# A change to a kernel

A Trainium2 kernel in raw Bass for eight cores. Each change is traced through the code before it is run; then its result is given, and at the end why.

## The inputs

From the reference program:

~~~python
D_MODEL = 1024
BATCH = 8
SEQ = 2048
DEPTH = 2
DEC_BATCH = 32
DEC_SEQ = 32
PAST_LEN = 1024
CHUNK = 64
LEFT_CHUNKS = 8
BAND = (LEFT_CHUNKS + 1) * CHUNK
Q_BLOCK = 128
HEAD_DIM = 64
A_HEADS = D_MODEL // (2 * HEAD_DIM)
B_HEADS = D_MODEL // HEAD_DIM
D_FF = 4 * D_MODEL
REL_CLIP = 128
ROPE_THETA = 10000.0
EPS = 1e-6
NEG_INF = -1e30
N_A = DEPTH // 2
N_B = DEPTH - N_A
def setup_inputs(seed: int = 0) -> dict:
    key = jax.random.key(seed)
    ks = jax.random.split(key, 20)
    f32 = jnp.float32
    lb = min(LEFT_CHUNKS * CHUNK, PAST_LEN)
    def nrm(k, shape, scale):
        return jax.random.normal(k, shape, f32) * scale
    return {
        "x_prompt": nrm(ks[0], (BATCH, SEQ, D_MODEL), 1.0),
        "x_sample": nrm(ks[1], (DEC_BATCH, DEC_SEQ, D_MODEL), 1.0),
        "cache_a_k": nrm(ks[2], (N_A, DEC_BATCH, PAST_LEN, A_HEADS, 2 * HEAD_DIM), 1.0),
        "cache_a_v": nrm(ks[3], (N_A, DEC_BATCH, PAST_LEN, A_HEADS, 2 * HEAD_DIM), 1.0),
        "cache_b_k": nrm(ks[4], (DEC_BATCH, lb, B_HEADS, HEAD_DIM), 1.0),
        "cache_b_v": nrm(ks[5], (DEC_BATCH, lb, B_HEADS, HEAD_DIM), 1.0),
        "g_attn": 1.0 + nrm(ks[6], (DEPTH, D_MODEL), 0.02),
        "w_a_qkv": nrm(ks[7], (N_A, D_MODEL, 3 * D_MODEL), D_MODEL ** -0.5),
        "a_lambda": nrm(ks[8], (N_A, 4, HEAD_DIM), 0.1),
        "a_subln": 1.0 + nrm(ks[9], (N_A, 2 * HEAD_DIM), 0.02),
        "w_a_o": nrm(ks[10], (N_A, D_MODEL, D_MODEL), D_MODEL ** -0.5),
        "g_kv": 1.0 + nrm(ks[11], (D_MODEL,), 0.02),
        "w_kv": nrm(ks[12], (D_MODEL, 2 * D_MODEL), D_MODEL ** -0.5),
        "w_b_q": nrm(ks[13], (N_B, D_MODEL, D_MODEL), D_MODEL ** -0.5),
        "b_rel": nrm(ks[14], (N_B, B_HEADS, 2 * REL_CLIP + 1), 0.5),
        "w_b_o": nrm(ks[15], (N_B, D_MODEL, D_MODEL), D_MODEL ** -0.5),
        "g_mlp": 1.0 + nrm(ks[16], (DEPTH, D_MODEL), 0.02),
        "w_ff1": nrm(ks[17], (DEPTH, D_MODEL, D_FF), D_MODEL ** -0.5),
        "w_ff2": nrm(ks[18], (DEPTH, D_FF, D_MODEL), 0.5 * D_FF ** -0.5),
        "g_final": 1.0 + nrm(ks[19], (D_MODEL,), 0.02),
    }
~~~

## The kernel

This version passes the check below. Parts that the changes do not touch are left out, as marked.

~~~python
import math
from collections import defaultdict
from contextlib import ExitStack
import numpy as np
import concourse.bass as bass
import concourse.mybir as mybir
from concourse.bass_utils import run_bass_kernel_spmd
F32 = mybir.dt.float32
BF16 = mybir.dt.bfloat16
AF = mybir.ActivationFunctionType
ALU = mybir.AluOpType
AX = mybir.AxisListType
D = 1024
SEQ = 2048
NT = 17
NTOK = NT * 128
# ... lines 17 to 26 left out
M_B = M_A + 34816
M_S = M_B + 34816
M_1 = M_S + 6848
M_2 = M_1 + 17600
M_3 = M_2 + 16448
M_4 = M_3 + 17408
BLOCKS = [(0, 512), (512, 512), (1024, 512), (1536, 512), (2048, 128)]
class Sig:
    def __init__(self, sem, step=1):
        self.sem = sem
        self.step = step
        self.total = 0
        self.base = 0
    def up(self):
        self.total += self.step
        return self.sem, self.step
    def at(self, k):
        return self.base + k * self.step
    def next_phase(self):
        self.base = self.total
def plan_a0():
    steps = []
    for j in range(8):
# ... lines 50 to 56 stand in the diff
    last = {}
    for g in range(count):
        last[9 * (g // ns) + steps[g % ns]["j"]] = g
    need = {}
    for u in range(8):
        for k in range(9):
            g = max(-1, u * ns + (k * (k + 1) // 2 + k if k < 8 else 36) - 7)
            need[g] = max(need.get(g, 0), 136 * u + min(16 * (k + 1), 136))
    weight = [2.5 if steps[g % ns]["first"] else 1.0 for g in range(count)]
    whole = sum(weight[:count - 24])
    mark = {-5: 16, -4: 32, -3: 40, -2: 48}
    m, w = 48, 0.0
    for g in range(-1, count):
        w += weight[g] if g >= 0 else 0.0
        m = max(m, need.get(g, 0), min(total, round(60 + (total - 60) * w / whole)))
        mark[g] = m
    for g in range(count - 2, -1, -1):
        mark[g] = max(mark[g], mark[g + 1] - 7)
    ends = [136 * (q // 9) + min(16 * (q % 9 + 1), 136) for q in range(72)]
    pairs, done = defaultdict(list), defaultdict(list)
    for q, x in enumerate(ends):
        pairs[min(g for g in mark if mark[g] >= x)].append(q)
    for f, g in last.items():
        done[g].append(f)
    return steps, ns, count, last, mark, pairs, done
A0_STEPS, A0_NS, A0_G, A0_LAST, A0_MARK, A0_PAIRS, A0_DONE = plan_a0()
# ... lines 83 to 100 left out
        for n, st in enumerate(steps):
# ... lines 102 to 126 left out
A1_STEPS, A1_NS, A1_G, A1_LAST, A1_MARK, A1_UNITS, A1_DONE, A1_BIASED = plan_a1()
def build_nc():
# ... lines 129 to 142 left out
    wao_d = din("w_a_o", [D, D])
# ... lines 144 to 153 left out
    cs_d = din("c_cs", [128, NT, 64])
# ... lines 155 to 162 left out
    with ExitStack() as es:
# ... lines 164 to 176 left out
        h = place("h", M_H, [128, NT, D], F32)
        A = place("A", M_A, [128, 8, NTOK], BF16)
        B = place("B", M_B, [128, 8, NTOK], BF16)
        cs = place("cs", M_S, [128, NT, 64], F32)
# ... lines 181 to 185 left out
        ss = place("ss", M_S + 6400, [128, NT], F32)
        rstd = place("rstd", M_S + 6496, [128, NT], F32)
# ... lines 188 to 194 left out
        PS_O = psum("pso", [128, 4, 512], F32)
# ... lines 196 to 199 left out
        def obank(k):
            return PS_O[:, k, :]
        cs_in, ident_in, pat_in, lamb_in, gsub_in = dsig("cs_in"), dsig("ident_in"), dsig("pat_in"), dsig("lamb_in"), dsig("gsub_in")
        x_in = [dsig("x_in%d" % t) for t in range(NT)]
# ... lines 204 to 206 left out
        w_in = [dsig("w_in%d" % i) for i in range(4)]
# ... lines 208 to 211 left out
        kst_done, vst_done, v_done, zero_done = sig("kst_done"), sig("vst_done"), sig("v_done"), sig("zero_done")
# ... lines 213 to 246 left out
            e.scalar_tensor_tensor(xn[ROW_SLOT[k]][:], h[:, t, :], rstd[:, t:t + 1], g[:], ALU.mult, ALU.mult).then_inc(*row_done.up())
        def sp_row(e, k, t):
            e.wait_ge(row_done.sem, k + 1)
            e.dma_start_transpose(out=A[:, :, t * 128:(t + 1) * 128], in_=xn[ROW_SLOT[k]][:]).then_inc(*row_in[ROW_SLOT[k]].up())
        def pool_load_w(e, dst, src2d, into):
            v = src2d.rearrange("(k p) n -> p k n", p=128)
            for i in range(4):
                e.dma_start(out=dst[:, i * 2:(i + 1) * 2, :], in_=v[:, i * 2:(i + 1) * 2, :]).then_inc(*into.up())
        def turn_queries(e, t):
            pt = obank(t % 2).bitcast(BF16)
            e.wait_ge(qrot_done.sem, t + 1)
            if t >= 2:
                e.wait_ge(b_done.sem, t - 1)
            for kc in range(8):
                ins = e.transpose(pt[:, kc * 128:(kc + 1) * 128], qr[t % 2][:, kc * 128:(kc + 1) * 128], ident[:])
            ins.then_inc(*qt_done.up())
        def phase_q0(block, load_w, grow, xn, junk, Wq, tcq, tsq, qr, lamb, lamt):
            r4 = "p (g c f) -> p g c f"
            @block.sync
            def _(e):
                def load_x(t):
                    e.dma_start(out=h[:, t, :], in_=x_d[t * 128:(t + 1) * 128, :]).then_inc(*x_in[t].up())
                e.dma_start(out=lamb[:], in_=alam_d.partition_broadcast(128)).then_inc(*lamb_in.up())
# ... lines 270 to 279 stand in the diff
            def _(e):
                e.dma_start(out=ident[:], in_=ident_d).then_inc(*ident_in.up())
                pool_load_w(e, Wq, wqkv_d[:, 0:D], w_in[0])
                e.dma_start(out=mkl[:], in_=mkl_d).then_inc(*pat_in.up())
                e.dma_start(out=mkr[:], in_=mkr_d).then_inc(*pat_in.up())
                e.wait_ge(w_in[0].sem, w_in[0].at(4))
                load_w(e, 0)
                load_w(e, 1)
                for t in range(NT):
                    tc, ts, dst = [x[t % 2][:].rearrange(r4, c=2, f=32) for x in (tcq, tsq, qr)]
                    e.wait_ge(qprod_done.sem, qprod_done.at(2 * t + 2))
                    if t >= 2:
                        e.wait_ge(qt_done.sem, qt_done.at(t - 1))
                    e.tensor_tensor(dst[:, :, 0, :], tc[:, :, 0, :], ts[:, :, 1, :], ALU.subtract)
                    e.tensor_tensor(dst[:, :, 1, :], tc[:, :, 1, :], ts[:, :, 0, :], ALU.add).then_inc(*qrot_done.up())
            @block.vector
            def _(e):
                def norm(t):
                    dve_reciprocal(e, t)
                    if t == 0:
                        e.wait_ge(grow_in.sem, grow_in.at(1))
                    if t >= 2:
                        e.wait_ge(xt_done.sem, xt_done.at(t - 1))
# ... lines 303 to 324 left out
                for t in range(NT + 2):
                    if t < NT:
# ... lines 327 to 334 left out
            def _(e):
# ... lines 336 to 338 left out
                for t in range(NT + 4):
                    if t < NT:
# ... lines 341 to 345 left out
                    if 1 <= t <= NT:
# ... lines 347 to 354 left out
            def _(e):
                def turn_rows(t):
                    pt = obank(2 + t % 2).bitcast(BF16)
# ... lines 358 to 360 left out
                    for kc in range(8):
                        ins = e.transpose(pt[:, kc * 128:(kc + 1) * 128], xn[t % 2][:, kc * 128:(kc + 1) * 128], ident[:])
                    ins.then_inc(*xt_done.up())
                def project(t):
                    if t == 0:
                        e.wait_ge(w_in[0].sem, w_in[0].at(4))
# ... lines 367 to 375 left out
                for t in range(NT + 1):
                    if t < NT:
# ... lines 378 to 383 left out
        def phase_q1(block, Wq, G, T16):
            nq = 8 * len(BLOCKS)
            @block.sync
            def _(e):
                for t in range(NT):
# ... lines 389 to 402 left out
            def _(e):
                e.wait_ge(gwa_in.sem, gwa_in.at(0))
                for t in range(NT):
                    dve_row(e, 34 + t, t, growa)
            @block.scalar
            def _(e):
                for n_ in range(nq):
                    (c0, n), c = BLOCKS[n_ // 8], n_ % 8
                    e.wait_ge(q_done.sem, q_done.at(n_ + 1))
                    e.activation(out=B[:, c, c0:c0 + n], in_=obank(n_ % 4)[:, 0:n], func=AF.Copy).then_inc(*b_done.up())
            @block.tensor
            def _(e):
                e.wait_ge(w_in[1].sem, w_in[1].at(0))
                e.wait_ge(relu_done.sem, relu_done.at(0))
                for n_ in range(nq):
                    (c0, n), c = BLOCKS[n_ // 8], n_ % 8
                    if c == 0:
                        for t in range(c0 // 128, (c0 + n) // 128):
# ... lines 421 to 423 left out
                    for kc in range(8):
                        ins = e.matmul(obank(n_ % 4)[:, 0:n], Wq[:, kc, c * 128:(c + 1) * 128], A[:, kc, c0:c0 + n],
# ... lines 426 to 428 left out
        def phase_a0(block, load_w, KT, Vx, PT, W, CK, CV, OC, SQ, ON, TC, TS, KST, VST, K16, Wo):
            def pair_cols(k):
                return (k * 256, 256) if k < 8 else (SEQ, 128)
            def f_kv(q):
                return PS_O[:, 2 + q % 2, :]
            @block.sync
            def _(e):
                def pair_out(q):
                    v, k = q // 9, q % 9
                    c0, n = pair_cols(k)
                    e.wait_ge(k16_done.sem, k16_done.at(q + 1))
                    e.dma_start_transpose(out=KT[v % 2][:, c0:c0 + n].rearrange("p (i t) -> p i t", t=128), in_=K16[q % 2][:, 0:n]).then_inc(*kt_in[q % 2].up())
                    e.wait_ge(krot_done.sem, krot_done.at(q + 1))
                    e.dma_start(out=ak_d[c0:c0 + n, v * 128:(v + 1) * 128].rearrange("(i p) d -> p i d", p=128),
                                in_=KST[q % 2][:, 0:n].rearrange("p (i d) -> p i d", d=128)).then_inc(*kout[q % 2].up())
                    e.wait_ge(vst_done.sem, vst_done.at(q + 1))
                    e.dma_start(out=av_d[c0:c0 + n, v * 128:(v + 1) * 128].rearrange("(i p) d -> p i d", p=128),
                                in_=VST[q % 2][:, 0:n].rearrange("p (i d) -> p i d", d=128)).then_inc(*vout[q % 2].up())
                def block_out(f):
                    c0, n = pair_cols(f % 9)
                    e.wait_ge(on_done.sem, on_done.at(f + 1))
                    e.dma_start_transpose(out=B[:, f // 9, c0:c0 + n].rearrange("p (i t) -> p i t", t=128),
                                          in_=ON[f % 3][:, 0:n // 128, :].rearrange("p i d -> p (i d)")).then_inc(*bt_in[f % 3].up())
                for g in range(-5, A0_G + 5):
# ... lines 453 to 456 left out
                    if g == A0_G - 18:
# ... lines 458 to 460 left out
            def _(e):
                def load_cache(u, x):
                    if u and x == 0:
                        e.wait_ge(pv_done.sem, pv_done.at(A0_NS * u))
                    e.dma_start(out=CK[:, x, :], in_=cakt_d[u][:, x, :]).then_inc(*ck_in[0].up())
                    e.dma_start(out=CV[:, x, :, :], in_=cavx_d[u][:, x, :, :]).then_inc(*cv_in[0].up())
                def rotate(q):
                    c0, n = pair_cols(q % 9)
                    tc, ts, dst = [x[q % 2][:, 0:n].rearrange("p (g c f) -> p g c f", c=2, f=32) for x in (TC, TS, KST)]
# ... lines 470 to 472 left out
                    e.tensor_tensor(dst[:, :, 0, :], tc[:, :, 0, :], ts[:, :, 1, :], ALU.subtract)
                    e.tensor_tensor(dst[:, :, 1, :], tc[:, :, 1, :], ts[:, :, 0, :], ALU.add).then_inc(*krot_done.up())
# ... lines 475 to 478 left out
                def values16(q):
                    v, k = q // 9, q % 9
                    c0, n = pair_cols(k)
                    e.wait_ge(vst_done.sem, vst_done.at(q + 1))
                    if v >= 2:
                        e.wait_ge(pv_done.sem, pv_done.at(A0_NS * (v - 1)))
                    e.tensor_copy(Vx[v % 2][:, 2 * k:2 * k + n // 128, 0:128], VST[q % 2][:, 0:n].rearrange("p (i d) -> p i d", d=128)).then_inc(*v_done.up())
                def squares(f):
                    n = 2 if f % 9 < 8 else 1
                    e.wait_ge(diff_done.sem, diff_done.at(4 * f + 4))
                    if f:
                        e.wait_ge(sum_done.sem, sum_done.at(f))
                    e.tensor_tensor(SQ[:, 0:n, :], OC[f % 3][:, 0:n, 0:129], OC[f % 3][:, 0:n, 0:129], ALU.mult).then_inc(*square_done.up())
                def power(f):
                    e.wait_ge(sum_done.sem, sum_done.at(f + 1))
                    e.tensor_tensor(S4[f % 2][:, 6:8], S4[f % 2][:, 4:6], half[:], ALU.pow).then_inc(*pow_done.up())
                for g in range(-5, A0_G + 5):
                    for q in A0_PAIRS[g]:
                        rotate(q)
                    for f in A0_DONE[g - 1]:
                        squares(f)
                    for f in A0_DONE[g - 2]:
                        power(f)
                    for q in A0_PAIRS[g]:
# ... lines 503 to 517 stand in the diff
                    c0, n = pair_cols(q % 9)
                    m, t0 = n // 128, 2 * (q % 9)
                    e.wait_ge(kv_done.sem, kv_done.at(q + 1))
                    if q >= 2:
                        e.wait_ge(krot_done.sem, krot_done.at(q - 1))
                    src = f_kv(q)[:, 0:n].rearrange("p (i g f) -> p i g f", i=m, f=32)
                    cosb = cs[:, t0:t0 + m, 0:32].unsqueeze(2).broadcast_to([128, m, 4, 32])
                    sinb = cs[:, t0:t0 + m, 32:64].unsqueeze(2).broadcast_to([128, m, 4, 32])
                    e.tensor_tensor(TC[q % 2][:, 0:n].rearrange("p (i g f) -> p i g f", i=m, f=32), src, cosb, ALU.mult).then_inc(*kprod_done.up())
                    e.tensor_tensor(TS[q % 2][:, 0:n].rearrange("p (i g f) -> p i g f", i=m, f=32), src, sinb, ALU.mult).then_inc(*kprod_done.up())
                    if q >= 2:
                        e.wait_ge(v_done.sem, v_done.at(q - 1))
                        e.wait_ge(vout[q % 2].sem, vout[q % 2].at(q // 2))
                    e.tensor_copy(VST[q % 2][:, 0:n], f_kv(q)[:, 256:256 + n]).then_inc(*vst_done.up())
                def differ(f):
                    n = 2 if f % 9 < 8 else 1
                    oc, s4 = OC[f % 3], S4[f % 2]
                    e.wait_ge(fin_act.sem, fin_act.at(f + 1))
                    if f >= 2:
                        e.wait_ge(on_done.sem, on_done.at(f - 1))
                    e.reciprocal(s4[:, 0:n], oc[:, 0:n, 257]).then_inc(*diff_done.up())
                    e.wait_ge(diff_done.sem, diff_done.at(4 * f + 1))
                    e.scalar_tensor_tensor(s4[:, 2:2 + n], oc[:, 0:n, 128], neglam[:, 0:1], s4[:, 0:n], ALU.mult, ALU.mult).then_inc(*diff_done.up())
# ... lines 541 to 560 left out
                e.memset(half[:], -0.5).then_inc(*zero_done.up())
                for i in range(2):
                    e.memset(Vx[i][:, :, 128:129], 1.0).then_inc(*zero_done.up())
                e.wait_ge(zero_done.sem, zero_done.at(3))
                for g in range(-5, A0_G + 5):
# ... lines 566 to 574 left out
            def _(e):
                def take_block(f):
# ... lines 577 to 580 left out
                    e.activation(out=OC[f % 3][:, 0:n, :], in_=PS_O[:, 0:n, 0:258], func=AF.Copy).then_inc(*fin_act.up())
                for g in range(A0_G):
                    st = A0_STEPS[g % A0_NS]
# ... lines 584 to 592 left out
            def _(e):
# ... lines 594 to 615 left out
                def scores(g):
                    u, st = g // A0_NS, A0_STEPS[g % A0_NS]
                    s, kt = PS_S[g % 2], KT[u % 2]
                    if st["kind"] == "keys":
                        if st["i"] == st["j"]:
                            need_keys(9 * u + st["i"])
                        if g >= 2:
                            e.wait_ge(exp_done.sem, exp_done.at(g - 1))
                        for b in range(2):
                            kb, q0 = 2 * st["i"] + b, st["j"] * 256
                            n = 128 if st["diag"] and b else 256
                            q0 += 256 - n
                            for a in range(2):
                                ins = e.matmul(s[:, a, b * 256:b * 256 + n], kt[64 * a:64 * a + 64, kb * 128:(kb + 1) * 128],
                                               B[64 * a:64 * a + 64, u, q0:q0 + n], start=True, stop=not st["diag"])
                            if st["diag"]:
                                for a in range(2):
                                    ins = e.matmul(s[:, a, b * 256:b * 256 + 64], mkl[64 * a:64 * a + 64, 0, :], mkr[64 * a:64 * a + 64, 0, 0:64],
                                                   start=False, stop=True)
                    elif st["kind"] == "new":
                        need_keys(9 * u + 8)
                        e.wait_ge(exp_done.sem, exp_done.at(g - 1))
                        for a in range(2):
                            e.matmul(s[:, a, 0:128], kt[64 * a:64 * a + 64, SEQ:SEQ + 128], B[64 * a:64 * a + 64, u, SEQ:SEQ + 128], start=True, stop=False)
                        for a in range(2):
                            ins = e.matmul(s[:, a, 0:128], mkl[64 * a:64 * a + 64, 1, :], mkr[64 * a:64 * a + 64, 1, :], start=False, stop=True)
# ... lines 642 to 653 stand in the diff
                    u, st = g // A0_NS, A0_STEPS[g % A0_NS]
                    f, pt, vx = 9 * u + st["j"], PT[g % 3], Vx[u % 2]
                    e.wait_ge(exp_done.sem, exp_done.at(g + 1))
                    if st["first"] and f:
                        e.wait_ge(fin_act.sem, fin_act.at(f))
                    if st["kind"] == "keys":
                        if st["i"] == st["j"]:
                            e.wait_ge(v_done.sem, v_done.at(9 * u + st["i"] + 1))
                        for i in range(2):
                            for b in range(2):
                                if st["diag"] and b > i:
                                    continue
                                c = b * 256 + (i * 128 if not (st["diag"] and b) else 0)
                                for a in range(2):
                                    ins = e.matmul(PS_O[:, i, a * 129:a * 129 + 129], pt[:, a, c:c + 128], vx[:, 2 * st["i"] + b, :],
                                                   start=(st["first"] and b == 0 and a == 0), stop=(st["diag"] and b == i), skip_group_check=True)
                    elif st["kind"] == "new":
                        e.wait_ge(v_done.sem, v_done.at(9 * u + 9))
                        for a in range(2):
# ... lines 673 to 684 stand in the diff
                e.wait_ge(a_done.sem, a_done.at(0))
                for g in range(-5, 0):
                    fill(g)
                    if g < -3:
                        turn_queries(e, g + 20)
                e.wait_ge(qprod_done.sem, qprod_done.at(0))
                e.wait_ge(b_done.sem, b_done.at(0))
                scores(0)
                scores(1)
                for g in range(A0_G):
                    if g + 2 < A0_G:
                        scores(g + 2)
                    fill(g)
                    values(g)
            next_phase()
        def phase_a1(block, load_w, load_cache, G, T16, KT, V, PT, W, CK, CV, ON, KST, VST, Wo):
            def f_bank(n):
                return PS_O[:, 2 + n % 2, :]
            def o_bank(f):
                return PS_O[:, f % 2, 0:260].rearrange("p (i a d) -> p i a d", i=2, a=2)
            def block_cols(f):
                return (f % 9 * 256, 256) if f % 9 < 8 else (SEQ, 128)
            def wait_unit(e, n):
# ... lines 708 to 717 left out
            def _(e):
                def unit_out(n):
                    u, i = n // 9, n % 9
                    if i in (6, 8):
                        c0, m = (0, 512) if i == 6 else (512, 128)
                        e.wait_ge(kst_done.sem, kst_done.at(2 * u + i // 2 - 2))
                        e.dma_start(out=bkt_d[u * 128:(u + 1) * 128, c0:c0 + m], in_=KST[:, c0:c0 + m]).then_inc(*kout[i // 2 - 3].up())
                    if i in (7, 8):
                        c0, m = (0, 512) if i == 7 else (512, 128)
                        e.wait_ge(vst_done.sem, vst_done.at(2 * u + i - 6))
                        e.dma_start(out=bv_d[c0:c0 + m, u * 128:(u + 1) * 128].rearrange("(i p) d -> p i d", p=128),
                                    in_=VST[:, c0:c0 + m].rearrange("p (i d) -> p i d", d=128)).then_inc(*vout[i - 7].up())
                def block_out(f):
                    c0, n = block_cols(f)
                    e.wait_ge(o_done.sem, o_done.at(f + 1))
                    e.dma_start_transpose(out=B[:, f // 9, c0:c0 + n].rearrange("p (i t) -> p i t", t=128),
                                          in_=ON[f % 4][:, 0:n]).then_inc(*bt_in[f % 4].up())
                for g in range(-2, A1_G + 3):
                    for n in A1_UNITS[g - 1]:
                        unit_out(n)
                    for f in A1_DONE[g - 2]:
# ... lines 739 to 747 left out
            def _(e):
                def keys16(u, i):
                    c0, n = ((0, 512), (512, 128))[i]
                    e.wait_ge(kst_done.sem, kst_done.at(2 * u + i + 1))
                    e.tensor_copy(KT[u % 2][:, 1536 + c0:1536 + c0 + n], KST[:, c0:c0 + n]).then_inc(*kt_pool.up())
                def values16(u, i):
                    c0, n = ((0, 512), (512, 128))[i]
                    e.wait_ge(vst_done.sem, vst_done.at(2 * u + i + 1))
                    e.tensor_copy(V[u % 2][:, 12 + 4 * i:12 + 4 * i + n // 128, :, 0:64],
                                  VST[:, c0:c0 + n].rearrange("p (i a d) -> p i a d", a=2, d=64)).then_inc(*v_pool.up())
                for g in range(-3, A1_G + 2):
# ... lines 759 to 771 left out
                    if g > 0 and g % A1_NS == 0 and g // A1_NS < 8:
                        load_cache(e, g // A1_NS)
                    if g == 7 * A1_NS + 2:
                        e.wait_ge(pv_done.sem, pv_done.at(7 * A1_NS))
                        load_half(e, Wo[1], wbo_d, 1)
                    if g == A1_G - 9:
                        e.wait_ge(unit_done.sem, unit_done.at(72))
                        load_half(e, Wo[0], wbo_d, 0)
            @block.vector
            def _(e):
# ... lines 782 to 803 left out
                def values_out(n):
# ... lines 805 to 807 left out
                        e.tensor_copy(V[u % 2][:, 2 * i - 2:2 * i + 2, :, 0:64], f_bank(n).rearrange("p (i a d) -> p i a d", a=2, d=64)).then_inc(*v_dve.up())
                        return
                    if i == 8:
                        e.wait_ge(kst_done.sem, kst_done.at(2 * u + 2))
                    c0, m, src = (0, 512, f_bank(n)) if i == 7 else (512, 128, f_bank(n)[:, 128:256])
                    if u:
                        e.wait_ge(vout[i - 7].sem, vout[i - 7].at(u))
                        e.wait_ge(v_pool.sem, v_pool.at(2 * u + i - 8))
                    e.tensor_copy(VST[:, c0:c0 + m], src).then_inc(*vst_done.up())
                def finish(f):
                    m = block_cols(f)[1] // 128
                    o, r = o_bank(f)[:, 0:m], R[f % 2][:].rearrange("p (i a) -> p i a", a=2)[:, 0:m]
                    e.wait_ge(pv_done.sem, pv_done.at(A1_LAST[f] + 1))
                    e.reciprocal(r, o[:, :, :, 64]).then_inc(*fin_dve.up())
                    if f >= 4:
                        e.wait_ge(bt_in[f % 4].sem, bt_in[f % 4].at(f // 4))
                    e.wait_ge(fin_dve.sem, fin_dve.at(f + 1))
                    e.tensor_tensor(ON[f % 4][:].rearrange("p (i a d) -> p i a d", a=2, d=64)[:, 0:m], o[:, :, :, 0:64],
                                    r.unsqueeze(3).broadcast_to([128, m, 2, 64]), ALU.mult).then_inc(*o_done.up())
                e.wait_ge(q_done.sem, q_done.at(0))
                for i in range(2):
                    e.memset(V[i][:, :, :, 64:65], 1.0).then_inc(*zero_done.up())
                e.wait_ge(g_done.sem, g_done.at(0))
# ... lines 831 to 838 stand in the diff
                        if n % 9 in (1, 3, 5, 7):
                            values_out(n)
# ... lines 841 to 846 stand in the diff
                    st = A1_STEPS[g % A1_NS]
                    n = st["cols"]
                    if st["kind"] == "far":
                        e.wait_ge(qk_done.sem, qk_done.at(g + 1))
                    else:
                        e.wait_ge(sb_done.sem, sb_done.at(A1_BIASED[g]))
                    if g >= 3:
                        e.wait_ge(pv_done.sem, pv_done.at(g - 2))
                    e.activation(out=PT[g % 3][:, :, 0:n], in_=PS_S[g % 2][:, :, 0:n], func=AF.Exp, scale=0.125).then_inc(*exp_done.up())
                def keys_out(n):
                    u, i = n // 9, n % 9
                    e.wait_ge(unit_done.sem, unit_done.at(n + 1))
                    if i < 6:
                        e.activation(out=KT[u % 2][:, 256 * i:256 * i + 512], in_=f_bank(n), func=AF.Copy).then_inc(*kt_act.up())
                        return
                    c0, m = (0, 512) if i == 6 else (512, 128)
                    if u:
                        e.wait_ge(kout[i // 2 - 3].sem, kout[i // 2 - 3].at(u))
                        e.wait_ge(kt_pool.sem, kt_pool.at(2 * u + i // 2 - 4))
                    e.activation(out=KST[:, c0:c0 + m], in_=f_bank(n)[:, 0:m], func=AF.Copy).then_inc(*kst_done.up())
                for g in range(-2, A1_G):
                    if g == 0:
                        wait_row(e, 49)
# ... lines 870 to 876 left out
            def _(e):
# ... lines 878 to 882 left out
                def project(c):
# ... lines 884 to 896 left out
                    elif i == 8 and r < 8:
                        kc, cost = r, 1
                        ins = e.matmul(f_bank(n)[:, 0:128], w[:, kc, 0:128], A[:, kc, SEQ:SEQ + 128], start=(kc == 0), stop=(kc == 7))
                    else:
                        t, c0 = (2 * i - 2 + r // 8, r // 8 * 128) if i < 8 else (16, 128)
                        kc, cost = r % 8, 1
                        ins = e.matmul(f_bank(n)[:, c0:c0 + 128], A[:, kc, t * 128:(t + 1) * 128], w[:, kc, 128:256], start=(kc == 0), stop=(kc == 7))
# ... lines 904 to 919 left out
                def scores(g):
# ... lines 921 to 924 left out
                    if st["kind"] == "new":
                        need_keys(u, 16)
                        for a in range(2):
                            e.matmul(s[:, a, 0:128], kt[64 * a:64 * a + 64, SEQ:SEQ + 128], B[64 * a:64 * a + 64, u, SEQ:SEQ + 128], start=True, stop=False)
                        for a in range(2):
                            ins = e.matmul(s[:, a, 0:128], mkl[64 * a:64 * a + 64, 1, :], mkr[64 * a:64 * a + 64, 1, :], start=False, stop=True)
                    elif st["kind"] == "cache":
                        e.wait_ge(ck_in[0].sem, ck_in[0].at(u))
                        for x in range(4):
                            for b in range(4):
                                for a in range(2):
                                    ins = e.matmul(s[:, a, x * 128 + b * 32:x * 128 + b * 32 + 32], CK[64 * a:64 * a + 64, x, b * 128:(b + 1) * 128],
                                                   B[64 * a:64 * a + 64, u, SEQ + 32 * x:SEQ + 32 * x + 32], start=True, stop=True)
                    else:
                        if st["kind"] == "near":
                            need_keys(u, 2 * st["j"] + 1)
                        for kb, c, t0, n in st["parts"]:
                            masked = [c + n - 64] if st["kind"] == "far" else []
                            q0 = st["j"] * 256 + t0
                            for a in range(2):
                                ins = e.matmul(s[:, a, c:c + n], kt[64 * a:64 * a + 64, kb * 128:(kb + 1) * 128], B[64 * a:64 * a + 64, u, q0:q0 + n],
# ... lines 946 to 950 left out
                def values(g):
                    u, st = g // A1_NS, A1_STEPS[g % A1_NS]
                    f, pt, v = 9 * u + st["j"], PT[g % 3], V[u % 2]
                    o = o_bank(f)
                    e.wait_ge(exp_done.sem, exp_done.at(g + 1))
                    if st["first"] and f >= 2:
                        e.wait_ge(o_done.sem, o_done.at(f - 1))
                    if st["kind"] == "new":
                        need_values(u, 16)
                        for a in range(2):
                            ins = e.matmul(o[:, 0, a, :], pt[:, a, 0:128], v[:, 16, a, :], start=(a == 0), stop=False, skip_group_check=True)
                    elif st["kind"] == "cache":
                        e.wait_ge(cv_in[0].sem, cv_in[0].at(u))
                        for b in range(4):
                            for a in range(2):
                                for x in range(4):
                                    ins = e.matmul(o[32 * x:32 * x + 32, 0, a, :], pt[:, a, x * 128 + b * 32:x * 128 + b * 32 + 32], CV[:, x, b, a, :],
                                                   start=False, stop=(b == 3), skip_group_check=True)
                    else:
                        if st["kind"] == "near":
                            need_values(u, 2 * st["j"] + 1)
                        for k, (kb, c, t0, n) in enumerate(st["parts"]):
                            for i in range(n // 128):
                                tile = t0 // 128 + i
                                for a in range(2):
                                    ins = e.matmul(o[:, tile, a, :], pt[:, a, c + i * 128:c + i * 128 + 128], v[:, kb, a, :],
# ... lines 977 to 983 stand in the diff
                    fill(g)
                scores(0)
                scores(1)
                for g in range(A1_G):
# ... lines 988 to 993 stand in the diff
            @block.sync
            def _(e):
                for t in range(NT):
                    sp_row(e, k0 + t, t)
            @block.gpsimd
            def _(e):
                load_first(e)
            @block.tensor
            def _(e):
                e.wait_ge(w_in[2 + l].sem, w_in[2 + l].at(0))
                for t in range(NT):
                    if t % 2 == 0:
                        f = 63 + t // 2
                        for i in range(3 if l == 0 else 4):
                            e.wait_ge(bt_in[i].sem, bt_in[i].at((f - i) // 3 - 23 if l == 0 else (f - i) // 4 - 17))
                    if t >= 2:
                        e.wait_ge(h_done.sem, h_done.at(t - 1))
                    for nh in range(2):
                        for kc in range(8):
                            w = Wo[:, kc, nh * 512:(nh + 1) * 512] if l == 0 else Wo[nh][:, kc, :]
                            ins = e.matmul(PS_S[t % 2][:, nh, :], B[:, kc, t * 128:(t + 1) * 128], w, start=(kc == 0), stop=(kc == 7))
                    ins.then_inc(*proj_done.up())
            @block.vector
            def _(e):
                for t in range(NT + 1):
                    if t < NT:
# ... lines 1020 to 1031 left out
            def _(e):
                e.wait_ge(pv_done.sem, pv_done.at(0))
                for t in range(NT):
# ... lines 1035 to 1038 left out
        def phase_mlp(block, l, k0, W1, W2, H1, load_group, load_next):
# ... lines 1040 to 1043 left out
            def _(e):
                if l == 0:
                    e.wait_ge(on_done.sem, on_done.at(0))
                    e.dma_start(out=growb[:], in_=g_attn_d[1].partition_broadcast(128)).then_inc(*gwb_in.up())
                    e.wait_ge(row_done.sem, k0 + NT)
# ... lines 1049 to 1051 left out
                    for t in range(NT):
                        sp_row(e, k0 + NT + t, t)
                else:
                    e.wait_ge(sb_done.sem, sb_done.at(0))
                    e.dma_start(out=growa[:], in_=g_fin_d.partition_broadcast(128)).then_inc(*gwa_in.up())
                    for t in range(NT):
# ... lines 1058 to 1062 left out
            def _(e):
                def squares(i):
                    c0, n = BLOCKS[work[i][1]]
# ... lines 1066 to 1082 left out
            def _(e):
                def relus(i):
                    c0, n = BLOCKS[work[i][1]]
# ... lines 1086 to 1105 left out
            def _(e):
                def next_row(t):
# ... lines 1108 to 1115 left out
                    if l == 0:
                        dve_row(e, k0 + NT + t, t, growb)
# ... lines 1118 to 1121 left out
                for i, (fg, bi) in enumerate(work):
                    for tt in range(tiles[i]):
                        t = BLOCKS[bi][0] // 128 + tt
                        e.wait_ge(down_done.sem, down_done.at(downs[i] + tt + 1))
                        if fg:
                            e.wait_ge(h_done.sem, h_done.at((fg - 1) * NT + t + 1))
# ... lines 1128 to 1130 left out
                next_row(NT - 1)
            @block.tensor
            def _(e):
                def up(i):
                    fg, bi = work[i]
                    c0, n = BLOCKS[bi]
                    if bi == 0:
                        e.wait_ge(w1_in[fg % 2].sem, w1_in[fg % 2].at(4 * (fg // 2 + fg % 2)))
                    if fg == 0:
                        for t in range(c0 // 128, (c0 + n) // 128):
                            wait_row(e, k0 + t)
                    for fc in range(8):
                        k = i * 8 + fc
                        if k >= 4:
                            e.wait_ge(relu_done.sem, relu_done.at(k - 3))
                        for kc in range(8):
                            ins = e.matmul(obank(fc % 4)[:, 0:n], W1[fg % 2][:, kc, fc * 128:(fc + 1) * 128], A[:, kc, c0:c0 + n],
                                           start=(kc == 0), stop=(kc == 7))
                        ins.then_inc(*up_done.up())
# ... lines 1150 to 1165 left out
                for s in [fin_act, vst_done] if l == 0 else [o_done, kst_done, vst_done, kt_act, v_dve]:
                    e.wait_ge(s.sem, s.total)
                e.wait_ge(h_done.sem, h_done.at(0))
                up(0)
                for i in range(len(work)):
                    if i + 1 < len(work):
                        up(i + 1)
                    down(i)
            next_phase()
        def load_w0(e, v):
            if v >= 2:
                e.wait_ge(kv_done.sem, kv_done.at(9 * (v - 1)))
            for i in range(2):
                src = wqkv_d[:, D + i * D + v * 128:D + i * D + (v + 1) * 128]
                e.dma_start(out=W0[v % 2][:, :, i * 128:(i + 1) * 128], in_=src.rearrange("(k p) n -> p k n", p=128)).then_inc(*wkv_in[v % 2].up())
        def load_w1(e, u):
            if u >= 2:
                e.wait_ge(unit_done.sem, unit_done.at(9 * (u - 1)))
            for i in range(2):
                src = wkv_d[:, i * D + u * 128:i * D + (u + 1) * 128]
                e.dma_start(out=W0[u % 2][:, :, i * 128:(i + 1) * 128], in_=src.rearrange("(k p) n -> p k n", p=128)).then_inc(*wkv_in[u % 2].up())
        def load_cache1(e, u):
            if u:
# ... lines 1189 to 1194 stand in the diff
                e.dma_start(out=dst[:, i * 4:(i + 1) * 4, :], in_=v[:, i * 4:(i + 1) * 4, nh * 512:(nh + 1) * 512]).then_inc(*w_in[3].up())
        def load_first0(e):
            e.wait_ge(pv_done.sem, pv_done.at(0))
            pool_load_w(e, W1[0], wff1_d[0][:, 0:1024], w1_in[0])
            e.wait_ge(proj_done.sem, proj_done.at(8))
            pool_load_w(e, W2[0], wff2_d[0][0:1024, :], w2_in[0])
        def load_first1(e):
            e.wait_ge(sb_done.sem, sb_done.at(0))
            pool_load_w(e, W1[0], wff1_d[1][:, 0:1024], w1_in[0])
            e.wait_ge(proj_done.sem, proj_done.at(NT))
            pool_load_w(e, W2[0], wff2_d[1][0:1024, :], w2_in[0])
        def load_group(e, l, fg):
            if fg == 1:
                e.wait_ge(proj_done.sem, proj_done.at(0))
            else:
                e.wait_ge(up_done.sem, up_done.at((fg - 1) * 5 * 8))
            pool_load_w(e, W1[fg % 2], wff1_d[l][:, fg * 1024:(fg + 1) * 1024], w1_in[fg % 2])
            if fg >= 2:
                e.wait_ge(down_done.sem, down_done.at((fg - 1) * NT))
            pool_load_w(e, W2[fg % 2], wff2_d[l][fg * 1024:(fg + 1) * 1024, :], w2_in[fg % 2])
        def load_wq1(e, downs):
            e.wait_ge(down_done.sem, down_done.at(3 * NT))
            pool_load_w(e, Wq, wbq_d, w_in[1])
# ... lines 1218 to 1227 left out
        Vx = places("Vx", 2, M_1 + 8704, 4416, [128, NT, 129], BF16)
        KT1 = places("KT1", 2, M_1, 8800, [128, NTOK], BF16)
        V1 = places("V1", 2, M_1 + 4352, 8800, [128, NT, 2, 65], BF16)
# ... lines 1231 to 1235 left out
        TC = places("TC", 2, M_3 + 8192, 1024, [128, 256], F32)
        TS = places("TS", 2, M_3 + 10240, 1024, [128, 256], F32)
# ... lines 1238 to 1247 left out
        PT = places("PT", 3, M_4, 2048, [128, 2, 512], BF16)
# ... lines 1249 to 1278 left out
def _const_tables():
    half = 32
    inv = 1.0 / (10000.0 ** (np.arange(half, dtype=np.float32) / half))
    pos = np.zeros((128, NT), np.float32)
# ... lines 1283 to 1299 left out
def kernel(x_prompt, x_sample, cache_a_k, cache_a_v, cache_b_k, cache_b_v,
# ... lines 1301 to 1332 left out
    y_p = np.stack([R[c]["y"][:SEQ] for c in range(N_CORES)])
    y_s = np.concatenate([R[c]["y"][SEQ:].reshape(4, 32, D) for c in range(N_CORES)])
    ak_p = np.stack([R[c]["ak"][:SEQ].reshape(SEQ, 8, 128) for c in range(N_CORES)])[None]
    av_p = np.stack([R[c]["av"][:SEQ].reshape(SEQ, 8, 128) for c in range(N_CORES)])[None]
    ak_s = np.concatenate([R[c]["ak"][SEQ:].reshape(4, 32, 8, 128) for c in range(N_CORES)])[None]
    av_s = np.concatenate([R[c]["av"][SEQ:].reshape(4, 32, 8, 128) for c in range(N_CORES)])[None]
# ... lines 1339 to 1345 left out
~~~

## The check

Each version is built for the chip and then run in the instruction-level simulator with its race detector on. The run must end, and the outputs must be finite and agree with the reference within bounds. A version can fail by a data race, a semaphore race, a deadlock, NaN or inf, wrong values, a read of memory that it has not written, or a refusal by the build. The simulator fills memory that was never written with NaN and refuses most reads of bytes that still belong to an earlier tile.

## Change 1, to the kernel above

~~~diff
--- before.py
+++ after.py
@@ -50,7 +50,7 @@
         for i in range(j + 1):
             steps.append(dict(kind="keys", j=j, i=i, first=(i == 0), diag=(i == j), cols=384 if i == j else 512))
     steps.append(dict(kind="new", j=8, i=0, first=True, diag=False, cols=128))
-    for i in (0, 2):
+    for i in (0, 4):
         steps.append(dict(kind="cache", j=8, i=i, first=False, diag=False, cols=512))
     ns, total = len(steps), 8 * 136
     count = 8 * ns
@@ -270,10 +270,10 @@
                 load_x(0)
                 e.dma_start(out=grow[:], in_=g_attn_d[0].partition_broadcast(128)).then_inc(*grow_in.up())
                 load_x(1)
+                e.wait_ge(w_in[0].sem, w_in[0].at(3))
+                load_x(2)
                 e.dma_start(out=cs[:], in_=cs_d).then_inc(*cs_in.up())
-                for t in range(2, NT):
-                    if t == 5:
-                        e.wait_ge(w_in[0].sem, w_in[0].at(4))
+                for t in range(3, NT):
                     load_x(t)
                 e.dma_start(out=gsubr[:], in_=asub_d.partition_broadcast(128)).then_inc(*gsub_in.up())
             @block.gpsimd
@@ -503,15 +503,17 @@
                         values16(q)
                         if q % 9 == 8 and q // 9 + 2 < 8:
                             load_w(e, q // 9 + 2)
-                    if 0 <= g < A0_G and g % A0_NS in (2, 8, 14, 20):
-                        load_cache(g // A0_NS, g % A0_NS // 6)
-                    if g == A0_G - 16:
+                    if 0 <= g < A0_G and g % A0_NS in (2, 7, 12, 17):
+                        load_cache(g // A0_NS, g % A0_NS // 5)
+                    if g == A0_G - 23:
                         e.wait_ge(kv_done.sem, kv_done.at(72))
+                        load_part(e, Wo, wao_d, w_in[2], 0)
+                    if g == A0_G - 18:
                         for i in range(2):
                             e.wait_ge(kt_in[i].sem, kt_in[i].at(36))
                             e.wait_ge(kout[i].sem, kout[i].at(36))
                             e.wait_ge(vout[i].sem, vout[i].at(36))
-                        pool_load_w(e, Wo, wao_d, w_in[2])
+                        load_part(e, Wo, wao_d, w_in[2], 1)
             @block.vector
             def _(e):
                 def products(q):
@@ -642,12 +644,13 @@
                     else:
                         e.wait_ge(ck_in[0].sem, ck_in[0].at(4 * u + 4))
                         e.wait_ge(exp_done.sem, exp_done.at(g - 1))
-                        for x in range(2):
-                            c0 = SEQ + 32 * (st["i"] + x)
-                            for b in range(8):
+                        for x in range(4):
+                            c0 = SEQ + 32 * x
+                            for b in range(4):
+                                kb = st["i"] + b
                                 for a in range(2):
-                                    ins = e.matmul(s[:, a, x * 256 + b * 32:x * 256 + b * 32 + 32],
-                                                   CK[64 * a:64 * a + 64, st["i"] + x, b * 128:(b + 1) * 128],
+                                    ins = e.matmul(s[:, a, x * 128 + b * 32:x * 128 + b * 32 + 32],
+                                                   CK[64 * a:64 * a + 64, x, kb * 128:(kb + 1) * 128],
                                                    B[64 * a:64 * a + 64, u, c0:c0 + 32], start=True, stop=True)
                     ins.then_inc(*qk_done.up())
                 def values(g):
@@ -673,12 +676,12 @@
                             ins = e.matmul(PS_O[:, 0, a * 129:a * 129 + 129], pt[:, a, 0:128], vx[:, 16, :], start=(a == 0), stop=False, skip_group_check=True)
                     else:
                         e.wait_ge(cv_in[0].sem, cv_in[0].at(4 * u + 4))
-                        for b in range(8):
+                        for b in range(4):
+                            kb = st["i"] + b
                             for a in range(2):
-                                for x in range(2):
-                                    s32 = 32 * (st["i"] + x)
-                                    ins = e.matmul(PS_O[s32:s32 + 32, 0, a * 129:a * 129 + 129], pt[:, a, x * 256 + b * 32:x * 256 + b * 32 + 32],
-                                                   CV[:, st["i"] + x, b, :], start=False, stop=(b == 7), skip_group_check=True)
+                                for x in range(4):
+                                    ins = e.matmul(PS_O[32 * x:32 * x + 32, 0, a * 129:a * 129 + 129], pt[:, a, x * 128 + b * 32:x * 128 + b * 32 + 32],
+                                                   CV[:, x, kb, :], start=False, stop=(kb == 7), skip_group_check=True)
                     ins.then_inc(*pv_done.up())
                 e.wait_ge(zero_done.sem, zero_done.at(3))
                 e.wait_ge(pat_in.sem, pat_in.at(0))
@@ -831,8 +834,6 @@
                 wait_row(e, 49)
                 wait_row(e, 50)
                 for g in range(-3, A1_G + 2):
-                    for f in A1_DONE[g - 1]:
-                        finish(f)
                     if 0 <= g + 2 < A1_G:
                         bias(g + 2)
                     for n in A1_UNITS[g]:
@@ -841,6 +842,8 @@
                     for n in A1_UNITS[g - 1]:
                         if n % 9 == 8:
                             values_out(n)
+                    for f in A1_DONE[g - 1]:
+                        finish(f)
             @block.scalar
             def _(e):
                 def weights(g):
@@ -977,7 +980,6 @@
                                                    start=(st["first"] and k == 0 and i == 0 and a == 0),
                                                    stop=(st["kind"] == "near" and k == tile), skip_group_check=True)
                     ins.then_inc(*pv_done.up())
-                e.wait_ge(zero_done.sem, zero_done.at(2))
                 e.wait_ge(b_done.sem, b_done.at(0))
                 e.wait_ge(h_done.sem, h_done.at(0))
                 for g in range(-3, 0):
@@ -988,6 +990,8 @@
                     if g + 2 < A1_G:
                         scores(g + 2)
                     fill(g)
+                    if g == 0:
+                        e.wait_ge(zero_done.sem, zero_done.at(2))
                     values(g)
             next_phase()
         def phase_out(block, l, k0, Wo, load_first):
@@ -1189,6 +1193,10 @@
                 e.wait_ge(pv_done.sem, pv_done.at(A1_NS * u))
             e.dma_start(out=CK1[:], in_=cbkt_d[u]).then_inc(*ck_in[0].up())
             e.dma_start(out=CV1[:], in_=cbvx_d[u]).then_inc(*cv_in[0].up())
+        def load_part(e, dst, src2d, into, x):
+            v = src2d.rearrange("(k p) n -> p k n", p=128)
+            for i in (2 * x, 2 * x + 1):
+                e.dma_start(out=dst[:, i * 2:(i + 1) * 2, :], in_=v[:, i * 2:(i + 1) * 2, :]).then_inc(*into.up())
         def load_half(e, dst, src2d, nh):
             v = src2d.rearrange("(k p) n -> p k n", p=128)
             for i in range(2):
~~~

### Trace

1. The hunks in order.
 - `plan_a0`: the cache steps change `i` from (0, 2) to (0, 4).
 - `phase_q0` sync: the hold `w_in[0].at(4)` before `load_x(5)` becomes `w_in[0].at(3)` before `load_x(2)` and the `cs` load.
 - `phase_a0` gpsimd: `load_cache` slots move to 2, 7, 12, 17; the Wo load splits, half 0 at `A0_G - 23` and half 1 at `A0_G - 18` (semaphore `w_in[2]`).
 - `phase_a0` tensor, scores: four sequences by four key blocks (`CK`, `PS_S`).
 - `phase_a0` tensor, values: the same split (`PT`, `CV`, `PS_O` bank 0).
 - `phase_a1` vector: `finish` moves after `bias` and `values_out`.
 - `phase_a1` tensor: the `zero_done.at(2)` wait moves from before the fills to just before `values(0)`.
 - `load_part` is a new helper beside `load_half`.

2. `plan_a0` counts. The key steps number 1+2+...+8 = 36, plus one `new` and two `cache`, so `A0_NS` = 39 and `A0_G` = 312, both unchanged. The new `i` values, 0 and 4, are now key-block bases, and both users of `st["i"]` in the cache branches add it to `b`. The plan stays consistent.

3. Sync in `phase_q0`. The new lines are `e.wait_ge(w_in[0].sem, w_in[0].at(3))` and `load_x(2)`. Could it deadlock? Gpsimd issues the ident DMA and then `pool_load_w(e, Wq, ..., w_in[0])` with no wait in between, and nothing there needs sync. The four increments arrive, so there is no deadlock.

4. Which increments meet that wait? `pool_load_w` runs `for i in range(4)` and issues four DMAs back to back, each ending in `.then_inc(*into.up())` on the one semaphore. The first waits that gpsimd makes are after all four. This is the first use of `w_in[0]` in the printed code, with base 0; a DMA increment is 16, so the four reach 64 and `at(3)` is 48.
 - If the DMAs finished strictly one after another, 48 would mean i = 0, 1, 2. Nothing makes them do so.
 - The Trainium skill's DMA page says each of the 16 engines adds its own +1, that DMAs in flight on one semaphore can fill each other's count, and that nothing orders DMAs across the engines.
 - So 48 can be met by DMAs 0, 1, 2, by 0, 1, 3, or by parts of all four. The old `at(4)` was 64, the whole sum, which only all the increments together can give.

5. Does any order between the DMAs rescue the wait? All four come from gpsimd's queue. The same page says that two DMAs through one engine and queue start in order but a later completion does not guarantee that the earlier one has finished writing, and that only the completion semaphore orders them. No wait stands between the four issues. Issue order therefore does not fix which increments make 48.

6. Does the ambiguity touch data? After the wait sync issues only `load_x(2)`, `cs` and further x tiles, into `h` and `cs`, not `Wq`. PE reads `Wq` behind `w_in[0].at(4)`, which is the full count. So the wait is for pacing and no value depends on it. A wait which different increments can meet is nevertheless a semaphore race by the check's definition, whatever it guards. The printed code elsewhere keeps clear of this form: `x_in` has one semaphore per tile for 17 DMAs on one queue, `kout`, `bt_in` and `kt_in` have one per slot, and `ck_in[0].at(4 * u + 4)` takes all four loads of a head. The suspicion stands.

7. `load_cache` slots. `g % 39 // 5` for 2, 7, 12, 17 gives 0, 1, 2, 3, so every sequence is loaded once. Head 7 loads at g = 275, 280, 285, 290. For u > 0, x = 0 waits `pv_done.at(39 * u)`, after all of the preceding head's cache values; the later x follow in the same program. Both cache steps (37 and 38) wait `ck_in[0].at(4 * u + 4)`, so the first step's need of all four sequences is covered.

8. Wo halves. `load_part` with x = 0 writes k 0..3, 4 x 1024 x 2 = 8192 bytes; x = 1 writes k 4..7. `TC` stands at `M_3 + 8192`, which fits a Wo at `M_3` whose first half covers the two W0 slots; the placements of Wo and W0 are left out. The first half waits `kv_done.at(72)`, and the second waits `kt_in`, `kout`, `vout` at 36, the old full set.
 - Does an earlier wait block gpsimd? `whole` sums the weights up to index 287, so the marks reach 1088 by g = 287 and pair 71 falls at 287 or sooner. `rotate(71)` precedes g = 289. PE reaches `fill(287)` with scores up to 289 = 273 + 16, a keys step, so it does not need the cache load at 290.
 - At g = 294 gpsimd has done `power` for blocks ending by 292, enough for the sync blocks around pair 71 if the left-out sync lag is a few steps. No cycle shows.

9. Cache scores. Columns are `x * 128 + b * 32`, x and b in 0..3: 0 to 511, each 32 wide, filling one 512-column bank per `a`. Every matmul is a complete group with `start=True`; clearing bits leaves the other columns' data. `kb` goes to 3 and then 7, so the `CK` slice ends at 1024. The `exp` of 512 columns reads only written ones.

10. Cache values. Weights `pt[:, a, x*128+b*32 : +32]` match the scores layout, and `CV[:, x, kb, :]` takes the same sequence and key block. Outputs start at partitions 0, 32, 64, 96 of bank 0. The `new` step opened the bank with `start=(a == 0)`, so all cache terms accumulate. Sequence x gets kb 0..3 and then 4..7, the full sum, with `stop` at 7.

11. `finish` after `bias(g + 2)`. Could PE wait for `o_done` while DVE waits in `bias(g + 2)`? `scores(g + 2)` comes in PE's iteration g after `values(g - 1)`. If that opens block f', it needs `finish(f' - 2)`, whose last step is at most g - 3, done in DVE iteration g - 2. `values_out` needs fills, not `o_done`. The path closes.

12. `zero_done` in `phase_a1`. The memsets write column 64 of `V`; the first PE reader is `values(0)`, and `if g == 0: e.wait_ge(zero_done.sem, zero_done.at(2))` stands before it. The fills and scores printed read `A`, W0, `KT` and `B`. The wait is still early enough.

13. Weighing. The layout change, the Wo split and both `phase_a1` moves hold in the printed lines. One fault remains, in the first phase: `w_in[0].at(3)` asks for 48 of 64 from four concurrent DMAs sharing a semaphore. It is in the program on every schedule and would be met first. The forecast is a semaphore race; what could overturn it is a detector that treats gpsimd's DMAs as completing in order, since no data depends on the wait.

Verdict before the run: it fails with a semaphore race (chance of passing: 21 in 100).

### Result

The version failed with a semaphore race.

~~~text
SemaphoreRace: SP (I-145) waits for semaphore $137 w_in0 >= 48, which can be met by Pool (I-166) (incremented it to 16), Pool (I-167) (incremented it to 32), Pool (I-168) (incremented it to 48) and also by Pool (I-167) (incremented it to 32), Pool (I-168) (incremented it to 48), Pool (I-169) (incremented it to 64): on hardware the wait may pass after either.
~~~

## Trying a fix

Step 4 found it: SP (I-145) is sync's `w_in[0].at(3)`, 48 of 64, and Pool (I-166) to (I-169) are the four Wq loads. A repair can count all four; `at(4)` at the moved place does, while still holding `load_x(2)` and `cs`.

~~~diff
--- before.py
+++ after.py
@@ -271,5 +271,5 @@
                 e.dma_start(out=grow[:], in_=g_attn_d[0].partition_broadcast(128)).then_inc(*grow_in.up())
                 load_x(1)
-                e.wait_ge(w_in[0].sem, w_in[0].at(3))
+                e.wait_ge(w_in[0].sem, w_in[0].at(4))
                 load_x(2)
                 e.dma_start(out=cs[:], in_=cs_d).then_inc(*cs_in.up())
~~~

Only all four increments make 64, so no alternative set can meet the wait. Gpsimd issues the four loads without needing sync, so no cycle forms, and the later x tiles and `cs` only arrive later. Printed waits on `w_in[2]` take its full total after the split. What remains is a fault that the first phase hid, most likely in the `Wo` halves at `A0_G - 23` and `A0_G - 18`, whose buffer placements are partly left out. Chance of passing: 83 in 100.

The patched version passed the check.

The pass confirms that `w_in[0].at(4)`, the full 64, removes the semaphore race and that the rest of change 1 satisfies this check; the patched version was not run on a chip. The patch cures the fault. It gives up the overlap of `load_x(2)` and `cs` with the last outstanding `Wq` load. The printed code shows no other partial count of this kind. The `Wo` risk rested on left-out placements, as the try says. No hunk was tested alone.

## Why change 1 failed

The deciding rule is that a wait below the full total is ambiguous when the increments come from DMAs in flight together. Its ground is the Trainium skill's DMA page: the engines finish independently, and a shared queue does not order completion. Before change 1 the full count protected these lines, ahead of tile 5.

On a chip no value would be harmed by the printed code (not run), since `project` takes the full count before it reads `Wq`.

The trace in hindsight. The forecast was right, by the right cause. Steps 4 and 5 decided it, and step 6 rightly kept the fault although no data hangs on it. Three details need correcting. In step 6, "only" leaves out the `gsubr` load at the end of the sync block, which does not read `Wq` either, and the check lists a semaphore race without defining it. In step 12, the printed scores also read `CK`, `mkl` and `mkr`, none of which the memsets write. Recounted: 39 steps, 312 in all, head 7's loads at 275, 280, 285 and 290, the Wo halves at 289 and 294. The doubt in step 13, a detector that takes the DMAs as completing in order, is settled by the message. The patched version's pass supports steps 7 to 12 for the simulator only. Step 8 rested on left-out placements and the left-out sync lag, and step 9 on a `PS_S` shape that is not printed.

To carry over. When a change lowers a wait threshold on a semaphore that several unordered DMAs share, check that only one set of increments can reach it; here only the full total of 64 qualifies, even for a wait that merely paces loads.
